# A change to a kernel

A Trainium2 kernel in Tile. Each change is traced through the code before it is run; then its result is given, and at the end why.

## The inputs

From the reference program:

~~~python
D_MODEL = 1024
BATCH = 1
SEQ = 512
DEPTH = 2
GRID_W = 64
CTX_LEN = 256
N_MOD = 6
N_BRANCH = 3
NORM_EPS = 1e-6
RNN_WIDTH = D_MODEL
RNN_BLOCKS = 16
RNN_BLOCK = RNN_WIDTH // RNN_BLOCKS
RNN_CONV = 4
RNN_PAD = (2, 1)
RNN_C = 8.0
ATTN_HEADS = 8
HEAD_DIM = 64
ATTN_WIDTH = ATTN_HEADS * 2 * HEAD_DIM
ROPE_PAIRS_AXIS = HEAD_DIM // 4
ROPE_BASE = 10000.0
Q_BLOCK = 128
CONV_WIDTH = D_MODEL
CONV_K = 31
CONV_PAD = ((CONV_K - 1) // 2, (CONV_K - 1) // 2)
D_FF = -(-8 * D_MODEL // (3 * 256)) * 256
OFF_RX = 0
OFF_K = OFF_RX + RNN_WIDTH
OFF_V = OFF_K + ATTN_WIDTH
CTX_COLS = OFF_V + ATTN_WIDTH
OFF_RG = CTX_COLS
OFF_Q = OFF_RG + RNN_WIDTH
OFF_CV = OFF_Q + ATTN_WIDTH
OFF_CG = OFF_CV + CONV_WIDTH
OFF_G = OFF_CG + CONV_WIDTH
IN_COLS = OFF_G + N_BRANCH * D_MODEL
kernel_name = 'hybrid_rglru_diffattn_conformer_dit'
~~~

The reference program's inputs, by name, type and shape:

~~~text
x: float32 [1, 512, 1024]
c: float32 [1, 1024]
ctx: float32 [1, 256, 1024]
c_ctx: float32 [1024]
w_mod: float32 [2, 1024, 6144]
b_mod: float32 [2, 6144]
g_norm1: float32 [2, 1024]
g_norm2: float32 [2, 1024]
w_in: float32 [2, 1024, 10240]
b_in: float32 [2, 10240]
rnn_conv_w: float32 [2, 4, 1024]
rnn_conv_b: float32 [2, 1024]
rnn_w_a: float32 [2, 2, 16, 64, 64]
rnn_b_a: float32 [2, 2, 1024]
rnn_w_x: float32 [2, 2, 16, 64, 64]
rnn_b_x: float32 [2, 2, 1024]
rnn_lambda: float32 [2, 2, 1024]
w_rnn_o: float32 [2, 1024, 1024]
lambda_qk: float32 [2, 4, 64]
g_subln: float32 [2, 128]
w_attn_o: float32 [2, 1024, 1024]
conv_dw_w: float32 [2, 31, 1024]
conv_dw_b: float32 [2, 1024]
conv_ln_g: float32 [2, 1024]
conv_ln_b: float32 [2, 1024]
w_conv_o: float32 [2, 1024, 1024]
w_out: float32 [2, 1024, 1024]
w_ffn_in: float32 [2, 1024, 5632]
w_ffn_out: float32 [2, 2816, 1024]
g_final: float32 [1024]
~~~

## The kernel

This version passes the check below. Parts that the changes do not touch are left out, as marked.

~~~python
import math
from contextlib import ExitStack
import concourse.bass as bass
import concourse.tile as tile
from concourse import bass_utils, mybir
from concourse.masks import make_identity
from concourse._compat import with_exitstack
F32 = mybir.dt.float32
F32R = mybir.dt.float32r
AF = mybir.ActivationFunctionType
ALU = mybir.AluOpType
AX = mybir.AxisListType
PSUM = bass.MemoryType.PSUM
DRAM = bass.MemoryType.DRAM
P = 128
D = 1024
NB = D // P
S = 512
C = 256
TA = S + C
SEG = [(0, S), (S, C)]
DEPTH = 2
EPS = 1e-6
DFF = 2816
CK = 31
O_RX, O_K, O_V, O_RG, O_Q, O_CV, O_CG, O_G = [i * D for i in range(8)]
PG1, PG2, PBIN, PCB, PDB, PGF = 0, 8, 16, 96, 104, 112
PCW, PBA, PBX, PLM, PLG, PLB, PSL = 128, 160, 176, 192, 208, 216, 224
# ... lines 29 to 34 stand in the diff
                       w_in, b_in, rnn_conv_w, rnn_conv_b, rnn_w_a, rnn_b_a, rnn_w_x, rnn_b_x, rnn_lambda, w_rnn_o,
                       lambda_qk, g_subln, w_attn_o, conv_dw_w, conv_dw_b, conv_ln_g, conv_ln_b, w_conv_o,
                       w_out, w_ffn_in, w_ffn_out, g_final, rope_c, rope_s, out, dbg=None):
    nc = tc.nc
    act, vec, pe, sy, gp = nc.scalar, nc.vector, nc.tensor, nc.sync, nc.gpsimd
    dbg = dbg or {}
    cp = ctx.enter_context(tc.tile_pool(name="cp", bufs=1))
    up = ctx.enter_context(tc.tile_pool(name="up", bufs=16))
    ap = ctx.enter_context(tc.tile_pool(name="ap", bufs=16))
    tp = ctx.enter_context(tc.tile_pool(name="tp", bufs=20))
    wp = ctx.enter_context(tc.tile_pool(name="wp", bufs=2))
    sp = ctx.enter_context(tc.tile_pool(name="sp", bufs=24))
    pp = ctx.enter_context(tc.tile_pool(name="pp", bufs=2, space=PSUM))
    dp = ctx.enter_context(tc.tile_pool(name="dp", bufs=1, space=DRAM))
    def ut():
        return up.tile([P, TA], F32R, tag="u", name="u")
    def at(dt=F32R):
        return ap.tile([P, TA], dt, tag="a", name="a")
    def tt(dt=F32):
        return tp.tile([P, 813], dt, tag="t", name="t")
    def ttr():
        return tt(F32R)
    def st(n=8):
        return sp.tile([P, 8], F32, tag="s", name="s")
    turn = [0]
    def sq():
        return pp.tile([P, 1024], F32, tag="sq", name="sq", bufs=2)
    def big():
        turn[0] = 0 if attn[0] else (turn[0] + 1) % 3
        return sq() if turn[0] else pp.tile([P, 1024], F32, tag="big", name="big", bufs=1)
    attn = [False]
    def small():
        return pp.tile([P, 512], F32, tag="small", name="small", bufs=2)
    def raw():
        return wp.tile([P, 1024], F32, tag="raw", name="raw", bufs=3)
    ident = cp.tile([P, P], F32, tag="ident", name="ident")
    make_identity(nc, ident)
    ones = cp.tile([P, P], F32, tag="ones", name="ones")
    gp.memset(ones, 1.0)
    meanv = cp.tile([P, 1], F32, tag="meanv", name="meanv")
    gp.memset(meanv, 1.0 / (32 * D))
    nmeanv = cp.tile([P, 1], F32, tag="nmeanv", name="nmeanv")
    gp.memset(nmeanv, -1.0 / (32 * D))
    epsv = cp.tile([P, 1], F32, tag="epsv", name="epsv")
# ... lines 79 to 81 left out
    gws = [cp.tile([P, 4, P], F32, tag=f"gw{i}", name=f"gw{i}") for i in range(2)]
# ... lines 83 to 85 left out
    thg = [[dp.tile([P, TA], F32, tag=f"thg{r}_{j}", name=f"thg{r}_{j}") for j in range(NB)] for r in range(3)]
    vsp = [dp.tile([P, TA], F32, tag=f"vsp{j}", name=f"vsp{j}") for j in range(NB)]
    part = [dp.tile([P, TA], F32, tag=f"part{j}", name=f"part{j}") for j in range(NB)]
# ... lines 89 to 98 left out
    def load_params(l):
# ... lines 100 to 125 left out
        ps = big()
# ... lines 127 to 134 left out
        r.sl = cp.tile([P, 1], F32, tag=f"sl{l}", name=f"sl{l}")
# ... lines 136 to 141 left out
        act.activation(w, ab, AF.Exp, scale=-1.0)
# ... lines 143 to 151 left out
        vec.scalar_tensor_tensor(q, q, 1.0, z, op0=ALU.add, op1=ALU.mult)
        vec.tensor_scalar(w, lm, -1.0, 0.0, op0=ALU.mult, op1=ALU.max)
        vec.scalar_tensor_tensor(q, q, 2.0, w, op0=ALU.mult, op1=ALU.add)
        r.c2 = cp.tile([P, 16], F32, tag=f"c2{l}", name=f"c2{l}")
        r.c4 = cp.tile([P, 16], F32, tag=f"c4{l}", name=f"c4{l}")
# ... lines 157 to 170 left out
        r.A = [cp.tile([P, 8, 2], F32, tag=f"A{l}{i}", name=f"A{l}{i}") for i in range(2)]
        return r
    def mod_steps(l, r, ch):
        ps = small()
# ... lines 175 to 181 left out
        ev = tt()
# ... lines 183 to 187 left out
        src = ps2[:, 0:256].rearrange("p (h q r) -> p h q r", h=2, q=4)
# ... lines 189 to 205 left out
    def drain(g):
        while True:
            try:
                next(g)
            except StopIteration as e:
                return e.value
    def wload(w, r0, nk, c0):
        rt = raw()
        n = nk * P
        sy.dma_start(rt[:, 0:n].rearrange("p (k c) -> p k c", c=P),
                     w[r0:r0 + n, c0:c0 + P].rearrange("(k p) c -> p k c", p=P))
        return rt
    def wsplit(rt, nk, later=None):
        n = nk * P
        hi = wp.tile([P, 1024], F32R, tag="whi", name="whi")
        lo = wp.tile([P, 1024], F32R, tag="wlo", name="wlo")
        act.copy(hi[:, 0:n], rt[:, 0:n])
        if later is None:
            vec.tensor_sub(lo[:, 0:n], rt[:, 0:n], hi[:, 0:n].bitcast(F32))
        else:
            later.append(lambda: vec.tensor_sub(lo[:, 0:n], rt[:, 0:n], hi[:, 0:n].bitcast(F32)))
        return hi, lo
    def kstep(ps, x, hi, lo, k, nk, segs):
        ws = slice(k * P, (k + 1) * P)
# ... lines 230 to 234 left out
    def gemm_steps(xs, w, r0, c0, segs):
        nk = len(xs)
        with tc.high_priority():
            hi, lo = wsplit(wload(w, r0, nk, c0), nk)
        ps = big()
        for k in range(nk):
            kstep(ps, xs[k], hi, lo, k, nk, segs)
            if k % 2 == 1 and k < nk - 1:
                yield 1
        tick()
        return ps
    def gemm(*args):
        return drain(gemm_steps(*args))
    def split(src, T, pool_tile, bias=0.0, scale=1.0):
        hi, lo = pool_tile(), pool_tile()
        if not isinstance(bias, float):
            act.activation(hi[:, 0:T], src, AF.Identity, bias=bias, scale=1.0)
            vec.scalar_tensor_tensor(lo[:, 0:T], src, bias, hi[:, 0:T].bitcast(F32), op0=ALU.add, op1=ALU.subtract)
        elif isinstance(scale, float) and scale == 1.0:
            act.copy(hi[:, 0:T], src)
            vec.tensor_sub(lo[:, 0:T], src, hi[:, 0:T].bitcast(F32))
        else:
            act.activation(hi[:, 0:T], src, AF.Identity, bias=0.0, scale=scale)
            vec.scalar_tensor_tensor(lo[:, 0:T], src, scale, hi[:, 0:T].bitcast(F32), op0=ALU.mult, op1=ALU.subtract)
        return hi, lo
    def colsum(fn, T, coef):
        segs = [s for s in SEG if s[0] < T]
        acc = big()
        for j in range(NB):
            b = fn(j)
            q = 32 * (j % 4)
            for s0, n in segs:
                pe.matmul(acc[q:q + 32, s0:s0 + n], ones[:, 0:32], b[:, s0:s0 + n], start=(j < 4), stop=(j >= 4))
        ev = tt()
        act.copy(ev[:, 0:T], acc[:, 0:T])
        ps = small()
        for b in range(T // P):
            pe.matmul(ps[:, b:b + 1], ev[:, b * P:(b + 1) * P], coef, start=True, stop=True)
        return ps[:, 0:T // P]
    def bcast(cols, T):
        ps = big()
        for b in range(T // P):
            dg = sp.tile([P, P], F32, tag="dg", name="dg", bufs=3)
            vec.tensor_scalar_mul(dg, ident, cols[:, b:b + 1])
            pe.matmul(ps[:, b * P:(b + 1) * P], ones, dg, start=True, stop=True)
        return ps
    def rstd_of(fn, T):
        ms = colsum(fn, T, meanv)
        n = T // P
        r = st()
        act.activation(r[:, 0:n], ms, AF.Sqrt, bias=epsv)
        r2 = st()
        vec.reciprocal(r2[:, 0:n], r[:, 0:n])
        return bcast(r2, T)
    def square(src, T):
        sq = tt()
        act.activation(sq[:, 0:T], src, AF.Square)
        return sq
    def norm_mod(h, T, r, i, segs):
        rs = rstd_of(lambda j: square(h[j][:, 0:T], T), T)
# ... lines 295 to 310 left out
    for tb in range(6):
        xr = raw()
# ... lines 313 to 323 left out
    drain(mod_steps(0, prm[0], 0))
    drain(mod_steps(0, prm[0], 1))
    sy.dma_start(cosT, rope_c)
    sy.dma_start(sinT, rope_s)
    for l in range(DEPTH):
        r = prm[l]
        co = l < DEPTH - 1
        T = TA if co else S
        segs = SEG if co else SEG[:1]
        def pb(off, b):
            i = PBIN + off // P + b
            return r.p[:, i:i + 1]
        def dump(name, ts, n):
            if name in dbg and l == dbg["l"]:
                for j, t in enumerate(ts):
                    o = t
                    if isinstance(t, tuple):
                        o = tt()
                        vec.tensor_add(o[:, 0:n], t[0][:, 0:n].bitcast(F32), t[1][:, 0:n].bitcast(F32))
                    sy.dma_start(dbg[name][j * P:(j + 1) * P, 0:n], o[:, 0:n])
        u = norm_mod(h, TA, r, 0, SEG)
        dump("u", u, TA)
        def gate_block(br, b):
            g = gemm(u, w_in[l], 0, O_G + br * D + b * P, segs)
            gs = tt()
            act.activation(gs[:, 0:T], g[:, 0:T], AF.Tanh, bias=pb(O_G + br * D, b), scale=0.5)
            sy.dma_start(thg[br][b][:, 0:T], gs[:, 0:T])
        def value_block(hd):
            v = gemm(u, w_in[l], 0, O_V + hd * P, SEG)
            vs = tt()
            act.activation(vs[:, 0:TA], v[:, 0:TA], AF.Identity, bias=pb(O_V, hd), scale=1.0)
            vt = big()
            for kb in range(6):
                pe.transpose(vt[:, kb * P:(kb + 1) * P], vs[:, kb * P:(kb + 1) * P], ident)
            vtm = tt()
            act.copy(vtm[:, 0:TA], vt[:, 0:TA])
            sy.dma_start(vsp[hd], vtm[:, 0:TA])
# ... lines 361 to 367 stand in the diff
                    f = q.pop(0)
                    f[0](*f[1:])
        if l == 0:
            background.extend(mod_steps(0, r, ch) for ch in (GA1, SH2, SC2, GA2))
        z = []
        for b in range(NB):
            cv = gemm(u, w_in[l], 0, O_CV + b * P, segs)
            cg = gemm(u, w_in[l], 0, O_CG + b * P, segs)
            cvs, th, zp = tt(), tt(), tt()
            act.activation(cvs[:, 0:T], cv[:, 0:T], AF.Identity, bias=pb(O_CV, b), scale=1.0)
            act.activation(th[:, 0:T], cg[:, 0:T], AF.Tanh, bias=pb(O_CG, b), scale=0.5)
            gp.memset(zp[:, 0:15], 0.0)
            gp.memset(zp[:, 527:542], 0.0)
            if co:
                gp.memset(zp[:, 798:813], 0.0)
            for s0, n in segs:
                d0 = 15 if s0 == 0 else 542
                vec.scalar_tensor_tensor(zp[:, d0:d0 + n], th[:, s0:s0 + n], 1.0, cvs[:, s0:s0 + n],
                                         op0=ALU.add, op1=ALU.mult)
            W = 783 if co else 512
            acc = tt()
            vec.tensor_scalar(acc[:, 0:W], zp[:, 0:W], r.p[:, PDW + b:PDW + b + 1], r.p[:, PDB + b:PDB + b + 1],
                              op0=ALU.mult, op1=ALU.add)
            for k in range(1, CK - 1):
                i = PDW + k * 8 + b
                vec.scalar_tensor_tensor(acc[:, 0:W], zp[:, k:k + W], r.p[:, i:i + 1], acc[:, 0:W],
                                         op0=ALU.mult, op1=ALU.add)
            k = CK - 1
            i = PDW + k * 8 + b
            zc = at(F32)
            for s0, n in segs:
                d0 = 0 if s0 == 0 else 527
# ... lines 400 to 516 stand in the diff
                _, stage, f = todo.pop(0)
                f()
                n -= 1
        def rope_split(hd, t, n):
            sw, hi, lo = tt(), ttr(), ttr()
            def swap(q):
                act.copy(sw[32 * q:32 * q + 32, 0:S], t[32 * (q ^ 1):32 * (q ^ 1) + 32, 0:S])
            todo.extend((hd, s, f) for s, f in [
                (0, lambda: swap(0)), (0, lambda: swap(1)), (0, lambda: swap(2)), (0, lambda: swap(3)),
                (1, lambda: vec.tensor_mul(t[:, 0:S], t[:, 0:S], cosT)),
                (1, lambda: vec.tensor_mul(sw[:, 0:S], sw[:, 0:S], sinT)),
                (1, lambda: vec.tensor_add(t[:, 0:S], t[:, 0:S], sw[:, 0:S])),
                (2, lambda: act.copy(hi[:, 0:n], t[:, 0:n])),
                (3, lambda: vec.tensor_sub(lo[:, 0:n], t[:, 0:n], hi[:, 0:n].bitcast(F32)))])
            return hi, lo
        def q_job(hd):
            def done(ps):
                qs = tt()
                act.activation(qs[:, 0:T], ps[:, 0:T], AF.Identity, bias=pb(O_Q, hd), scale=0.125)
                heads[hd] = [rope_split(hd, qs, T)]
            return u, w_in[l], 0, O_Q + hd * P, segs, None, done
        def k_job(hd):
            def done(ps):
                ks = tt()
# ... lines 541 to 586 stand in the diff
                        load(i + 3)
                    if k == 4 and los:
                        los.pop()()
                    if k == nk - 1:
                        done(ps)
                    yield 1
        def scores(hd, qt):
            qhl, khl = heads[hd][0:2]
            ksegs = SEG if qt < 4 else SEG[1:]
            k0 = ksegs[0][0]
            kw = TA - k0
            sps = [sq(), sq()]
            qsl = slice(qt * P, (qt + 1) * P)
            for s0, n in ksegs:
                for i, (qq, kk) in enumerate(((0, 0), (0, 1), (1, 0))):
                    for m in range(2):
                        mr = slice(64 * m, 64 * m + 64)
                        pe.matmul(sps[m][:, s0:s0 + n], qhl[qq][mr, qsl], khl[kk][mr, s0:s0 + n],
                                  start=(i == 0), stop=(i == 2))
            mx, sm, f = st(), st(), st()
            es = [tt(), tt()]
            def expo(m):
                act.activation(es[m][:, 0:kw], sps[m][:, k0:TA], AF.Exp, bias=mx[:, m:m + 1],
                               accum_out=sm[:, m:m + 1])
            def combine():
                vec.reciprocal(f[:, 0:2], sm[:, 0:2])
                vec.scalar_tensor_tensor(f[:, 2:3], f[:, 1:2], sm[:, 0:1], r.nl, op0=ALU.mult, op1=ALU.mult)
                vec.scalar_tensor_tensor(es[0][:, 0:kw], es[1][:, 0:kw], f[:, 2:3], es[0][:, 0:kw],
                                         op0=ALU.mult, op1=ALU.add)
# ... lines 616 to 630 left out
        def mix(hd, qt, wt, f, kw):
            vtm, osb, ssq = heads[hd][2:5]
            nk = kw // P
# ... lines 634 to 640 left out
            jk = sp.tile([P, P], F32, tag="dg", name="jk", bufs=3)
            act.activation(jk, oq, AF.Square, accum_out=ssq[:, qt:qt + 1])
        def head_norm(hd):
            osb, ssq = heads[hd][3:5]
            ms2, rr, t1 = st(), st(), st()
            ss = slice(0, nq)
            def one():
                vec.tensor_scalar(ms2[:, ss], ssq[:, ss], 1.0 / P, EPS, op0=ALU.mult, op1=ALU.add)
            def two():
                act.activation(rr[:, ss], ms2[:, ss], AF.Ln)
                act.activation(rr[:, ss], rr[:, ss], AF.Exp, scale=-0.5)
            def three():
                vec.tensor_mul(t1[:, ss], rr[:, ss], rr[:, ss])
                vec.scalar_tensor_tensor(t1[:, ss], t1[:, ss], -0.5, ms2[:, ss], op0=ALU.mult, op1=ALU.mult)
                vec.scalar_tensor_tensor(rr[:, ss], t1[:, ss], 1.5, rr[:, ss], op0=ALU.add, op1=ALU.mult)
                for qt in range(nq):
                    oq = osb[:, qt * P:(qt + 1) * P]
                    gp.tensor_scalar_mul(oq, oq, rr[:, qt:qt + 1])
            return [one, two, three, lambda: head_out(hd)]
        def head_out(hd):
            osb = heads[hd][3]
            hi, lo = at(), at()
            for g0, gn in ((0, 4), (4, 2)):
                if g0 >= nq:
                    break
                ot = small()
                for i in range(gn):
                    pe.transpose(ot[:, i * P:(i + 1) * P], osb[:, (g0 + i) * P:(g0 + i + 1) * P], ident)
                sl = slice(g0 * P, (g0 + gn) * P)
                act.activation(hi[:, sl], ot[:, 0:gn * P], AF.Identity, bias=0.0, scale=r.sl)
                vec.scalar_tensor_tensor(lo[:, sl], ot[:, 0:gn * P], r.sl, hi[:, sl].bitcast(F32),
# ... lines 672 to 684 stand in the diff
                share *= 5
# ... lines 686 to 692 stand in the diff
            nonlocal done_steps
            while done_steps + 0.5 < n and next(side, None) is not None:
# ... lines 695 to 705 stand in the diff
                    hd, qt = it
                    if qt == 0:
                        while len(heads.get(hd, ())) < 2:
                            fill_to(done_steps + 1)
                        while todo and todo[0][0] <= hd:
                            flush(1)
                        vtm = tt()
                        sy.dma_start(vtm[:, 0:TA], vsp[hd])
                        heads[hd] += [vtm, tt(), st()]
                    if i in (0, 1):
                        act.preload_act_table_set("natural_log_exp_and_others")
                    w, f, kw, expo1, combine = scores(hd, qt)
                    cur = (it, w, f, kw)
                    flush(2)
                fill_to(due[i][0])
                if before is None:
                    expo1()
                    combine()
                else:
# ... lines 725 to 749 stand in the diff
                ss = slice(s0, s0 + n)
                vec.scalar_tensor_tensor(dst[:, ss], ps[:, ss], r.mod[:, ga * 8 + j, v:v + 1], old[:, ss],
                                         op0=ALU.mult, op1=ALU.add)
        h = []
        for j in range(NB):
            hj = tt()
            sy.dma_start(hj[:, 0:T], hres[j][:, 0:T])
            ps = gemm(ms, w_out[l], 0, j * P, segs)
            resid(hj, ps, hj, GA1, j)
            h.append(hj)
        dump("h1", h, T)
        u = norm_mod(h, T, r, 1, segs)
        parts = [(0, 8), (8, 7), (15, 7)]
        if l == 0:
            prm.append(load_params(1))
            background.extend(mod_steps(1, prm[1], ch) for ch in range(6))
        def ffn_in(f):
            g = gemm(u, w_ffn_in[l], 0, f * P, segs)
            p = gemm(u, w_ffn_in[l], 0, DFF + f * P, segs)
            s = tt()
            act.activation(s[:, 0:T], g[:, 0:T], AF.Silu)
            vec.tensor_mul(s[:, 0:T], p[:, 0:T], s[:, 0:T])
            return s
        pend = []
        for pi, (f0, fn) in enumerate(parts):
            fs = [split(s[:, 0:T], T, at) for s in pend]
            for f in range(f0 + len(pend), f0 + fn):
                fs.append(split(ffn_in(f)[:, 0:T], T, at))
# ... lines 778 to 786 left out
    rs = rstd_of(lambda j: square(h[j][:, 0:S], S), S)
# ... lines 788 to 791 left out
        ps = small()
# ... lines 793 to 811 left out
def kernel(**inputs):
# ... lines 813 to 820 left out
    for name in _INS + ['rope_c', 'rope_s']:
        a = _np.ascontiguousarray(consts[name] if name in consts else inputs[name])
        arrays[f"in_{name}_dram"] = a
        args.append(nc.dram_tensor(f"in_{name}_dram", a.shape, _mybir.dt.from_np(a.dtype), kind="ExternalInput").ap())
    for i, (shape, dtype) in enumerate(_OUTS):
        dt = _mybir.dt.from_np(_np.dtype(dtype))
        args.append(nc.dram_tensor(f"out_{i}_dram", shape, dt, kind="ExternalOutput").ap())
# ... lines 828 to 832 left out
~~~

## The check

Each version is built for the chip and then run in the instruction-level simulator with its race detector on. The run must end, and the outputs must be finite and agree with the reference within bounds. A version can fail by a data race, a semaphore race, a deadlock, NaN or inf, wrong values, a read of memory that it has not written, or a refusal by the build. The simulator fills memory that was never written with NaN and refuses most reads of bytes that still belong to an earlier tile. Tile gives a tile its slot at its first write; tiles of one tag take their slots in the order in which the code first writes them, while other ready work may be reordered; a deadlock over slots is found when the kernel is built. The race detector takes semaphore waits and drains, with what follows from them, as order. Queue order serves between TensorE's matmuls and transposes, except in the row-tile case below; on another engine it does not order a compute instruction's write after an earlier compute instruction's read, whatever the distance. It also counts as data races, when nothing orders them, two engines on one PSUM bank and 32-partition quadrant, reads included; two matmuls from different row tiles of one tiling mode into one bank and quadrant; and two Pool instructions in which different Q7 cores both read or both write the same 16 partitions, the cores being counted from each operand's start partition. A wait on an engine's compute instruction covers its earlier compute instructions. Most reads of SBUF or PSUM bytes last written under another tensor's name are refused, padding included.

## Change 1, to the kernel above

~~~diff
--- before.py
+++ after.py
@@ -29,6 +29,9 @@
 PDW, PBM = 256, 512
 NP = 560
 LEAD = 12
+FILL = [[3, 3, 3, 3, 3, 3, 2, 2, 4, 2], [3, 3, 3, 3, 3, 3, 2, 2, 4, 2]]
+FILL_RNN = [[0, 0, 0, 1, 1, 1, 1, 0], [0, 0, 0, 1, 1, 1, 1, 0]]
+GELU = math.sqrt(2.0 / math.pi)
 SH1, SC1, GA1, SH2, SC2, GA2 = range(6)
 @with_exitstack
 def kernel_body(ctx: ExitStack, tc: tile.TileContext, x, c, ctxt, c_ctx, w_mod, b_mod, g_norm1, g_norm2,
@@ -361,7 +364,7 @@
         fill = []
         for b in range(NB):
             fill += [(value_block, b), (gate_block, 2, b), (gate_block, 0, b)]
-        fill_a = [(gate_block, 1, b) for b in range(NB)]
+        fill += [(gate_block, 1, b) for b in range(NB)]
         def filler(q, n=1):
             for _ in range(n):
                 if q:
@@ -400,117 +403,251 @@
                 vec.scalar_tensor_tensor(zc[:, s0:s0 + n], zp[:, d0 + k:d0 + k + n], r.p[:, i:i + 1],
                                          acc[:, d0:d0 + n], op0=ALU.mult, op1=ALU.add)
             z.append(zc)
-            filler(fill, 3 if b < 4 else 2)
-        def layer_norm():
-            mu = colsum(lambda j: z[j], T, nmeanv)
+            filler(fill, FILL[l][b])
+        ac, ar, aa, ms, held = [], [], [], [], []
+        early, late, heads, todo = [], [], {}, []
+        nq = T // P
+        def wide():
+            return pp.tile([P, 1024], F32, tag="big", name="big", bufs=1)
+        def norm_lane():
             n = T // P
-            mc = st()
-            act.copy(mc[:, 0:n], mu)
-            mb = bcast(mc, T)
+            acc, ev, mc, rs = [], [], st(), st()
+            def add(j, src):
+                q = 32 * (j % 4)
+                if j == 0:
+                    acc.append(wide())
+                for s0, w in segs:
+                    pe.matmul(acc[-1][q:q + 32, s0:s0 + w], ones[:, 0:32], src[:, s0:s0 + w],
+                              start=(j < 4), stop=(j >= 4))
+            def evac():
+                ev.append(tt())
+                act.copy(ev[-1][:, 0:T], acc[-1][:, 0:T])
+            def turn(coef):
+                acc.append(small())
+                for b in range(n):
+                    pe.matmul(acc[-1][:, b:b + 1], ev[-1][:, b * P:(b + 1) * P], coef, start=True, stop=True)
+            def mean():
+                act.copy(mc[:, 0:n], acc[-1][:, 0:n])
+            def spread(cols):
+                acc.append(wide())
+                for b in range(n):
+                    dg = sp.tile([P, P], F32, tag="dg", name="dg", bufs=3)
+                    vec.tensor_scalar_mul(dg, ident, cols[:, b:b + 1])
+                    pe.matmul(acc[-1][:, b * P:(b + 1) * P], ones, dg, start=True, stop=True)
+            sqs = {}
+            def center(j):
+                vec.tensor_add(z[j][:, 0:T], z[j][:, 0:T], acc[-1][:, 0:T])
+                sqs[j] = tt()
+                act.activation(sqs[j][:, 0:T], z[j][:, 0:T], AF.Square)
+            def root():
+                act.activation(rs[:, 0:n], acc[-1][:, 0:n], AF.Sqrt, bias=epsv)
+                vec.reciprocal(rs[:, 0:n], rs[:, 0:n])
+            n1 = {}
+            def silu(j):
+                n1[j] = tt()
+                vec.tensor_mul(n1[j][:, 0:T], z[j][:, 0:T], acc[-1][:, 0:T])
+                act.activation(n1[j][:, 0:T], n1[j][:, 0:T], AF.Silu, bias=r.p[:, PLB + j:PLB + j + 1],
+                               scale=r.p[:, PLG + j:PLG + j + 1])
+            def parts(j):
+                ac.append(split(n1.pop(j)[:, 0:T], T, at))
+            head = [lambda j=j: add(j, z[j]) for j in range(NB - 1)]
+            tail = [lambda: add(NB - 1, z[NB - 1]), None, evac, None, lambda: turn(nmeanv), None, mean, None,
+                    lambda: spread(mc), None]
+            for j in range(NB + 2):
+                if j < NB:
+                    tail.append(lambda j=j: center(j))
+                if j == 2:
+                    tail += [None] * NB
+                if j > 1:
+                    tail.append(lambda j=j: add(j - 2, sqs.pop(j - 2)))
+            tail += [None, evac, None, lambda: turn(meanv), None, root, None, None, None, lambda: spread(rs), None]
             for j in range(NB):
-                vec.tensor_add(z[j][:, 0:T], z[j][:, 0:T], mb[:, 0:T])
-            rs = rstd_of(lambda j: square(z[j][:, 0:T], T), T)
+                tail += [lambda j=j: silu(j), lambda j=j: parts(j)]
+            return head, tail
+        class Block:
+            pass
+        blocks = {}
+        def rx_job(b):
+            k = blocks[b] = Block()
+            k.gw = gws[b % 2]
+            def start():
+                for g, wsrc in ((0, rnn_w_a), (2, rnn_w_x)):
+                    for e in range(2):
+                        sy.dma_start(k.gw[64 * e:64 * e + 64, g:g + 2, 64 * e:64 * e + 64],
+                                     wsrc[l, :, 2 * b + e].rearrange("d i o -> i d o"))
+            def cw(i):
+                return r.p[:, PCW + i * 8 + b:PCW + i * 8 + b + 1]
+            def done(rx):
+                xp = k.xp = tt()
+                gp.memset(xp[:, 0:2], 0.0)
+                gp.memset(xp[:, 514:516], 0.0)
+                gp.memset(xp[:, 772:773], 0.0)
+                act.activation(xp[:, 2:514], rx[:, 0:S], AF.Identity, bias=pb(O_RX, b), scale=1.0)
+                act.activation(xp[:, 516:772], rx[:, S:TA], AF.Identity, bias=pb(O_RX, b), scale=1.0)
+            def one():
+                k.a0 = tt()
+                vec.tensor_scalar(k.a0[:, 0:770], k.xp[:, 0:770], cw(0), r.p[:, PCB + b:PCB + b + 1],
+                                  op0=ALU.mult, op1=ALU.add)
+            def tap(i):
+                vec.scalar_tensor_tensor(k.a0[:, 0:770], k.xp[:, i:770 + i], cw(i), k.a0[:, 0:770],
+                                         op0=ALU.mult, op1=ALU.add)
+            def last(s0, n):
+                if s0 == 0:
+                    k.xr = tt()
+                d0 = 0 if s0 == 0 else 514
+                vec.scalar_tensor_tensor(k.xr[:, s0:s0 + n], k.xp[:, d0 + 3:d0 + 3 + n], cw(3), k.a0[:, d0:d0 + n],
+                                         op0=ALU.mult, op1=ALU.add)
+                if s0:
+                    del k.a0, k.xp
+            def after(rx):
+                done(rx)
+                early.extend([one, lambda: tap(1), lambda: tap(2), lambda: last(*SEG[0]), lambda: last(*SEG[1])])
+            return u, w_in[l], 0, O_RX + b * P, SEG, start, after
+        def rg_job(b):
+            k = blocks[b]
+            def done(rg):
+                k.ge = tt()
+                act.activation(k.ge[:, 0:T], rg[:, 0:T], AF.Identity, bias=pb(O_RG, b), scale=1.0)
+                early.extend([g1, g2, g3, g4, g5])
+                late.extend(late_steps(b))
+            def g1():
+                k.gx = tt()
+                vec.tensor_mul(k.gx[:, 0:T], k.ge[:, 0:T], k.ge[:, 0:T])
+            def g2():
+                vec.tensor_scalar(k.gx[:, 0:T], k.gx[:, 0:T], GELU * 0.044715, GELU, op0=ALU.mult, op1=ALU.add)
+            def g3():
+                vec.tensor_mul(k.gx[:, 0:T], k.gx[:, 0:T], k.ge[:, 0:T])
+            def g4():
+                act.activation(k.gx[:, 0:T], k.gx[:, 0:T], AF.Tanh)
+            def g5():
+                vec.scalar_tensor_tensor(k.ge[:, 0:T], k.gx[:, 0:T], 1.0, k.ge[:, 0:T], op0=ALU.add, op1=ALU.mult)
+                del k.gx
+            return u, w_in[l], 0, O_RG + b * P, segs, None, done
+        def late_steps(b):
+            k = blocks[b]
+            k.th, k.ti, k.al, k.tl = [None] * 2, [None] * 2, [None] * 2, [None] * 2
+            A = slice(0, TA)
+            def gate(g):
+                k.ps = wide()
+                for s0, n in SEG:
+                    pe.matmul(k.ps[:, s0:s0 + n], k.gw[:, g, :], k.xr[:, s0:s0 + n], start=True, stop=True)
+            def bend(to, d, base):
+                to[d] = tt()
+                hb = r.p[:, base + d * 8 + b:base + d * 8 + b + 1]
+                act.activation(to[d][:, A], k.ps[:, A], AF.Tanh, bias=hb, scale=0.5)
+                del k.ps
+            def t_log(d):
+                c2 = r.c2[:, d * 8 + b:d * 8 + b + 1]
+                k.tl[d] = tt()
+                act.activation(k.tl[d][:, A], k.th[d][:, A], AF.Tanh, bias=c2, scale=c2)
+            def decay(d):
+                c2 = r.c2[:, d * 8 + b:d * 8 + b + 1]
+                k.al[d] = tt()
+                act.activation(k.al[d][:, A], k.th[d][:, A], AF.Exp, bias=c2, scale=c2)
+            def decay2(d):
+                c4 = r.c4[:, d * 8 + b:d * 8 + b + 1]
+                act.activation(k.th[d][:, A], k.th[d][:, A], AF.Exp, bias=c4, scale=c4)
+            def t_in(d):
+                vec.scalar_tensor_tensor(k.ti[d][:, A], k.ti[d][:, A], 1.0, k.xr[:, A], op0=ALU.add, op1=ALU.mult)
+                if d:
+                    del k.xr
+            def expm1(d):
+                vec.scalar_tensor_tensor(k.tl[d][:, A], k.th[d][:, A], 1.0, k.tl[d][:, A], op0=ALU.add, op1=ALU.mult)
+                k.th[d] = None
+            def root(d):
+                act.activation(k.tl[d][:, A], k.tl[d][:, A], AF.Sqrt, scale=-0.25)
+            def b_in_(d):
+                vec.tensor_mul(k.ti[d][:, A], k.ti[d][:, A], k.tl[d][:, A])
+            def scan(d, ctx_part):
+                hh, al, ti = k.tl[d], k.al[d], k.ti[d]
+                s0, n = SEG[1 if ctx_part else 0]
+                sl = slice(s0, s0 + n)
+                if d == 0:
+                    init = 0.0 if ctx_part else hh[:, TA - 1:TA]
+                    vec.tensor_tensor_scan(hh[:, sl], al[:, sl], ti[:, sl], init, op0=ALU.mult, op1=ALU.add)
+                else:
+                    init = 0.0 if ctx_part else hh[:, S:S + 1]
+                    vec.tensor_tensor_scan(hh[:, sl][:, ::-1], al[:, sl][:, ::-1], ti[:, sl][:, ::-1], init,
+                                           op0=ALU.mult, op1=ALU.add)
+                if not ctx_part:
+                    k.al[d] = k.ti[d] = None
+            def join():
+                vec.tensor_add(k.tl[0][:, 0:T], k.tl[0][:, 0:T], k.tl[1][:, 0:T])
+                k.tl[1] = None
+            def gated():
+                o = k.tl[0]
+                vec.scalar_tensor_tensor(o[:, 0:T], o[:, 0:T], 0.5, k.ge[:, 0:T], op0=ALU.mult, op1=ALU.mult)
+                del k.ge
+            def out():
+                if b < 2:
+                    held.append(k)
+                else:
+                    parts(k)
             res = []
-            for j in range(NB):
-                n1 = tt()
-                vec.tensor_mul(n1[:, 0:T], z[j][:, 0:T], rs[:, 0:T])
-                act.activation(n1[:, 0:T], n1[:, 0:T], AF.Silu, bias=r.p[:, PLB + j:PLB + j + 1],
-                               scale=r.p[:, PLG + j:PLG + j + 1])
-                res.append(split(n1[:, 0:T], T, at))
+            for d in range(2):
+                res += [lambda d=d: gate(d), lambda d=d: bend(k.th, d, PBA), None,
+                        lambda d=d: gate(2 + d), lambda d=d: bend(k.ti, d, PBX),
+                        lambda d=d: t_log(d), lambda d=d: decay(d), lambda d=d: decay2(d),
+                        lambda d=d: t_in(d), lambda d=d: expm1(d)]
+            res += [lambda: root(0), lambda: root(1)]
+            for d in range(2):
+                res += [lambda d=d: b_in_(d), lambda d=d: scan(d, True), lambda d=d: scan(d, False)]
+            return res + [join, gated, out]
+        def parts(k):
+            ar.append(split(k.tl[0][:, 0:T], T, at))
+            k.tl[0] = None
+        def c_job(b):
+            ld = []
+            def start():
+                ld.append(tt())
+                sy.dma_start(ld[0][:, 0:T], thg[2][b][:, 0:T])
+            def done(ps):
+                g = ld.pop()
+                vec.scalar_tensor_tensor(g[:, 0:T], g[:, 0:T], 1.0, ps[:, 0:T], op0=ALU.add, op1=ALU.mult)
+                sy.dma_start(part[b][:, 0:T], g[:, 0:T])
+                if b == NB - 1:
+                    while held:
+                        parts(held.pop(0))
+            return ac, w_conv_o[l], 0, b * P, segs, start, done
+        def r_job(b):
+            ld = []
+            def start():
+                for src in (thg[0][b], part[b]):
+                    t = tt()
+                    sy.dma_start(t[:, 0:T], src[:, 0:T])
+                    ld.append(t)
+            def done(ps):
+                g, pr = ld
+                vec.scalar_tensor_tensor(g[:, 0:T], g[:, 0:T], 1.0, ps[:, 0:T], op0=ALU.add, op1=ALU.mult)
+                vec.tensor_add(g[:, 0:T], g[:, 0:T], pr[:, 0:T])
+                sy.dma_start(part[b][:, 0:T], g[:, 0:T])
+                ld.clear()
+            return ar, w_rnn_o[l], 0, b * P, segs, start, done
+        def gate_job(br, b):
+            def done(ps):
+                gs = tt()
+                act.activation(gs[:, 0:T], ps[:, 0:T], AF.Tanh, bias=pb(O_G + br * D, b), scale=0.5)
+                sy.dma_start(thg[br][b][:, 0:T], gs[:, 0:T])
+            return u, w_in[l], 0, O_G + br * D + b * P, segs, None, done
+        def value_job(hd):
+            def done(v):
+                vs = tt()
+                act.activation(vs[:, 0:TA], v[:, 0:TA], AF.Identity, bias=pb(O_V, hd), scale=1.0)
+                def turn():
+                    vt = wide()
+                    for kb in range(6):
+                        pe.transpose(vt[:, kb * P:(kb + 1) * P], vs[:, kb * P:(kb + 1) * P], ident)
+                    vtm = tt()
+                    act.copy(vtm[:, 0:TA], vt[:, 0:TA])
+                    sy.dma_start(vsp[hd], vtm[:, 0:TA])
+                early.extend([None, None, turn])
+            return u, w_in[l], 0, O_V + hd * P, SEG, None, done
+        def fill_jobs(n):
+            res = []
+            for _ in range(min(n, len(fill))):
+                f = fill.pop(0)
+                res.append(value_job(f[1]) if f[0] is value_block else gate_job(*f[1:]))
             return res
-        ac = layer_norm()
-        filler(fill, len(fill))
-        dump("zc", ac, T)
-        ms = []
-        def project_steps(ys, w, br, stage):
-            for b in range(NB):
-                g = tt()
-                sy.dma_start(g[:, 0:T], thg[br][b][:, 0:T])
-                if stage > 0:
-                    pr = tt()
-                    sy.dma_start(pr[:, 0:T], part[b][:, 0:T])
-                ps = yield from gemm_steps(ys, w, 0, b * P, segs)
-                o = g
-                vec.scalar_tensor_tensor(o[:, 0:T], g[:, 0:T], 1.0, ps[:, 0:T], op0=ALU.add, op1=ALU.mult)
-                if stage > 0:
-                    vec.tensor_add(o[:, 0:T], o[:, 0:T], pr[:, 0:T])
-                if stage < 2:
-                    sy.dma_start(part[b][:, 0:T], o[:, 0:T])
-                else:
-                    ms.append(split(o[:, 0:T], T, ut, scale=0.5))
-                yield 1
-        def rnn_block(b):
-            gw = gws[b % 2]
-            for g, wsrc in ((0, rnn_w_a), (2, rnn_w_x)):
-                for e in range(2):
-                    sy.dma_start(gw[64 * e:64 * e + 64, g:g + 2, 64 * e:64 * e + 64],
-                                 wsrc[l, :, 2 * b + e].rearrange("d i o -> i d o"))
-            rx = gemm(u, w_in[l], 0, O_RX + b * P, SEG)
-            xp = tt()
-            gp.memset(xp[:, 0:2], 0.0)
-            gp.memset(xp[:, 514:516], 0.0)
-            gp.memset(xp[:, 772:773], 0.0)
-            act.activation(xp[:, 2:514], rx[:, 0:S], AF.Identity, bias=pb(O_RX, b), scale=1.0)
-            act.activation(xp[:, 516:772], rx[:, S:TA], AF.Identity, bias=pb(O_RX, b), scale=1.0)
-            a0, xr = tt(), tt()
-            def cw(k):
-                return r.p[:, PCW + k * 8 + b:PCW + k * 8 + b + 1]
-            vec.tensor_scalar(a0[:, 0:770], xp[:, 0:770], cw(0), r.p[:, PCB + b:PCB + b + 1], op0=ALU.mult, op1=ALU.add)
-            for k in (1, 2):
-                vec.scalar_tensor_tensor(a0[:, 0:770], xp[:, k:770 + k], cw(k), a0[:, 0:770], op0=ALU.mult, op1=ALU.add)
-            for s0, n in SEG:
-                d0 = 0 if s0 == 0 else 514
-                vec.scalar_tensor_tensor(xr[:, s0:s0 + n], xp[:, d0 + 3:d0 + 3 + n], cw(3), a0[:, d0:d0 + n],
-                                         op0=ALU.mult, op1=ALU.add)
-            rg = gemm(u, w_in[l], 0, O_RG + b * P, segs)
-            ge = tt()
-            act.activation(ge[:, 0:T], rg[:, 0:T], AF.Gelu_apprx_tanh, bias=pb(O_RG, b), scale=1.0)
-            hs = []
-            for d in range(2):
-                def gate(g, hb):
-                    ps = big()
-                    for s0, n in SEG:
-                        pe.matmul(ps[:, s0:s0 + n], gw[:, g, :], xr[:, s0:s0 + n], start=True, stop=True)
-                    th = tt()
-                    act.activation(th[:, 0:TA], ps[:, 0:TA], AF.Tanh, bias=hb, scale=0.5)
-                    return th
-                cc = d * 8 + b
-                th = gate(d, r.p[:, PBA + cc:PBA + cc + 1])
-                ti = gate(2 + d, r.p[:, PBX + cc:PBX + cc + 1])
-                c2, c4 = r.c2[:, cc:cc + 1], r.c4[:, cc:cc + 1]
-                al, tl = tt(), tt()
-                act.activation(al[:, 0:TA], th[:, 0:TA], AF.Exp, bias=c2, scale=c2)
-                act.activation(tl[:, 0:TA], th[:, 0:TA], AF.Tanh, bias=c2, scale=c2)
-                act.activation(th[:, 0:TA], th[:, 0:TA], AF.Exp, bias=c4, scale=c4)
-                vec.scalar_tensor_tensor(tl[:, 0:TA], th[:, 0:TA], 1.0, tl[:, 0:TA], op0=ALU.add, op1=ALU.mult)
-                act.activation(tl[:, 0:TA], tl[:, 0:TA], AF.Sqrt, scale=-0.25)
-                vec.scalar_tensor_tensor(ti[:, 0:TA], ti[:, 0:TA], 1.0, xr[:, 0:TA], op0=ALU.add, op1=ALU.mult)
-                vec.tensor_mul(ti[:, 0:TA], ti[:, 0:TA], tl[:, 0:TA])
-                hh = tl
-                if d == 0:
-                    vec.tensor_tensor_scan(hh[:, S:TA], al[:, S:TA], ti[:, S:TA], 0.0, op0=ALU.mult, op1=ALU.add)
-                    vec.tensor_tensor_scan(hh[:, 0:S], al[:, 0:S], ti[:, 0:S], hh[:, TA - 1:TA],
-                                           op0=ALU.mult, op1=ALU.add)
-                else:
-                    vec.tensor_tensor_scan(hh[:, S:TA][:, ::-1], al[:, S:TA][:, ::-1], ti[:, S:TA][:, ::-1], 0.0,
-                                           op0=ALU.mult, op1=ALU.add)
-                    vec.tensor_tensor_scan(hh[:, 0:S][:, ::-1], al[:, 0:S][:, ::-1], ti[:, 0:S][:, ::-1],
-                                           hh[:, S:S + 1], op0=ALU.mult, op1=ALU.add)
-                hs.append(hh)
-            o = hs[0]
-            vec.tensor_add(o[:, 0:T], o[:, 0:T], hs[1][:, 0:T])
-            vec.tensor_mul(o[:, 0:T], o[:, 0:T], ge[:, 0:T])
-            return split(o[:, 0:T], T, at)
-        ar = [rnn_block(0)]
-        drain(project_steps(ac, w_conv_o[l], 2, 0))
-        for b in range(1, NB):
-            ar.append(rnn_block(b))
-            if b % 2 == 1:
-                filler(fill_a)
-        dump("ar", ar, T)
-        nq = T // P
-        heads, aa = {}, []
-        todo = []
         def flush(n):
             stage = None
             while todo and n > 0 and stage in (None, todo[0][1]):
@@ -541,46 +678,31 @@
                 act.activation(ks[:, 0:TA], ps[:, 0:TA], AF.Identity, bias=pb(O_K, hd), scale=1.0)
                 heads[hd].append(rope_split(hd, ks, TA))
             return u, w_in[l], 0, O_K + hd * P, SEG, None, done
-        def r_job(b):
-            ld = []
-            def start():
-                for src in (thg[0][b], part[b]):
-                    t = tt()
-                    sy.dma_start(t[:, 0:T], src[:, 0:T])
-                    ld.append(t)
-            def done(ps):
-                g, pr = ld
-                vec.scalar_tensor_tensor(g[:, 0:T], g[:, 0:T], 1.0, ps[:, 0:T], op0=ALU.add, op1=ALU.mult)
-                vec.tensor_add(g[:, 0:T], g[:, 0:T], pr[:, 0:T])
-                sy.dma_start(part[b][:, 0:T], g[:, 0:T])
-            return ar, w_rnn_o[l], 0, b * P, segs, start, done
-        def g_job(b):
-            def done(ps):
-                gs = tt()
-                act.activation(gs[:, 0:T], ps[:, 0:T], AF.Tanh, bias=pb(O_G + D, b), scale=0.5)
-                sy.dma_start(thg[1][b][:, 0:T], gs[:, 0:T])
-            return u, w_in[l], 0, O_G + D + b * P, segs, None, done
         def product_stream(jobs):
             raws, ws = {}, {}
             def load(i):
                 if i < len(jobs) and i not in raws:
-                    raws[i] = wload(*jobs[i][1:2], jobs[i][2], len(jobs[i][0]), jobs[i][3])
+                    raws[i] = wload(*jobs[i][1:2], jobs[i][2], NB, jobs[i][3])
             def prep(i):
                 if i < len(jobs) and i not in ws:
                     load(i)
-                    ws[i] = wsplit(raws[i], len(jobs[i][0]), los)
+                    ws[i] = wsplit(raws[i], NB, los)
             los = []
             prep(0)
             los.pop()()
             load(1)
             load(2)
             for i, (xs, w, r0, c0, sg, start, done) in enumerate(jobs):
+                if i in marks:
+                    marks[i]()
                 if start:
                     start()
                 hi, lo = ws[i]
-                ps = big()
-                nk = len(xs)
+                ps = big() if i >= first else sq()
+                nk = NB
                 for k in range(nk):
+                    while len(xs) <= k:
+                        pop(norm or late)
                     kstep(ps, xs[k], hi, lo, k, nk, sg)
                     if k == 2:
                         prep(i + 1)
@@ -672,13 +794,26 @@
                                          op0=ALU.mult, op1=ALU.subtract)
             aa.append((hi, lo))
         tiles = [(hd, qt) for hd in range(NB) for qt in range(nq)]
-        jobs = [q_job(0), k_job(0)] + [r_job(b) for b in range(NB)]
+        n_conv, n_norm = FILL[l][NB:]
+        jobs, marks, due_late = fill_jobs(n_conv), {}, []
+        with_norm = len(jobs)
+        jobs += [rx_job(0), rg_job(0)] + fill_jobs(n_norm) + [rx_job(1), rg_job(1)]
+        due_late.append(len(jobs))
+        jobs += [c_job(b) for b in range(NB)]
+        due_late.append(len(jobs))
+        for b in range(2, NB):
+            jobs += [rx_job(b), rg_job(b)]
+            due_late.append(len(jobs))
+            jobs += fill_jobs(FILL_RNN[l][b])
+        jobs += [q_job(0), k_job(0)]
+        first = len(jobs)
+        due_late.append(first)
+        jobs += [r_job(b) for b in range(NB)]
         for hd in range(1, NB):
             jobs += [q_job(hd), k_job(hd)]
-        jobs += [g_job(f[2]) for f in fill_a]
-        fill_a.clear()
+        jobs += fill_jobs(len(fill))
         n_steps = 8 * len(jobs)
-        due, at_step = [], 16.0
+        due, at_step = [], 8.0 * first
         for hd, qt in tiles:
             share = 16 / nq if co is False else (1.75 if qt < 4 else 4.5)
             if hd == 0:
@@ -686,7 +821,6 @@
             due.append((at_step + 0.3 * share + LEAD, at_step + share + LEAD))
             at_step += share
         due.append((n_steps, n_steps))
-        attn[0] = True
         side = product_stream(jobs)
         done_steps = 0
         def fill_to(n):
@@ -695,11 +829,36 @@
                 done_steps += 1
         def nothing():
             pass
+        def pop(lane):
+            f = lane.pop(0)
+            if f is not None:
+                f()
         with tc.manual_schedule(engines={mybir.EngineType.PE, mybir.EngineType.Activation, mybir.EngineType.DVE}):
-            fill_to(16 + LEAD)
+            norm_head, norm = norm_lane()
+            while norm_head:
+                pop(norm_head)
+            while done_steps < 8 * first:
+                fill_to(done_steps + 1)
+                if early:
+                    pop(early)
+                if done_steps > 8 * with_norm and norm:
+                    pop(norm)
+                elif late and done_steps > 8 * with_norm:
+                    end = min(8 * d for d in due_late + [n_steps] if 8 * d > done_steps)
+                    for _ in range(-(-len(late) // (end - done_steps))):
+                        pop(late)
+                flush(1)
+            while early:
+                pop(early)
+            while late:
+                pop(late)
+            dump("zc", ac, T)
+            dump("ar", ar, T)
+            attn[0] = True
+            fill_to(8 * first + LEAD)
             while todo:
                 flush(9)
-            before, late = None, []
+            before, after = None, []
             for i, it in enumerate(tiles + [None]):
                 cur, expo1, combine = None, nothing, nothing
                 if it is not None:
@@ -725,25 +884,42 @@
                     (bh, bq), w, f, kw = before
                     wt = turn_weights(w, kw, expo1)
                     combine()
-                    if late:
-                        late.pop(0)()
+                    if after:
+                        after.pop(0)()
                     flush(2)
                     fill_to(due[i][1])
                     mix(bh, bq, wt, f, kw)
-                    if late:
-                        late.pop(0)()
+                    if after:
+                        after.pop(0)()
                     if bq == nq - 1:
-                        late = head_norm(bh)
-                        late.pop(0)()
+                        after = head_norm(bh)
+                        after.pop(0)()
                     flush(2)
                 before = cur
             fill_to(n_steps)
             while todo:
                 flush(9)
-            while late:
-                late.pop(0)()
+            while after:
+                after.pop(0)()
         attn[0] = False
         dump("aa", aa, T)
+        def project_steps(ys, w, br, stage):
+            for b in range(NB):
+                g = tt()
+                sy.dma_start(g[:, 0:T], thg[br][b][:, 0:T])
+                if stage > 0:
+                    pr = tt()
+                    sy.dma_start(pr[:, 0:T], part[b][:, 0:T])
+                ps = yield from gemm_steps(ys, w, 0, b * P, segs)
+                o = g
+                vec.scalar_tensor_tensor(o[:, 0:T], g[:, 0:T], 1.0, ps[:, 0:T], op0=ALU.add, op1=ALU.mult)
+                if stage > 0:
+                    vec.tensor_add(o[:, 0:T], o[:, 0:T], pr[:, 0:T])
+                if stage < 2:
+                    sy.dma_start(part[b][:, 0:T], o[:, 0:T])
+                else:
+                    ms.append(split(o[:, 0:T], T, ut, scale=0.5))
+                yield 1
         drain(project_steps(aa, w_attn_o[l], 1, 2))
         def resid(dst, ps, old, ga, j):
             for v, (s0, n) in enumerate(segs):
~~~

### Trace

1. Hunks in order.
 - Constants FILL, FILL_RNN and GELU are added.
 - `fill` now takes the eight branch-1 gates; `fill_a` goes.
 - `filler(fill, FILL[l][b])` replaces 3/2. `layer_norm`, `rnn_block` and the early `project_steps` give way to `norm_lane` (tags big, small, t, a, s, dg), `rx_job`/`rg_job`/`late_steps` (gws, tags t, a and big), `c_job`, `r_job`, `gate_job` and `value_job`.
 - `product_stream` takes its PSUM from `sq()` below `first` and pops lanes when `xs` is short.
 - The job list, `due_late` and `first` are new.
 - The driver loop interleaves stream, early, norm and late steps. The attention list `late` becomes `after`.
 - `project_steps` moves behind attention.

2. Fill counts. The first eight entries of FILL sum to 3*6+2+2 = 22. `fill` has 24 + 8 = 32 entries, and value 7 is entry 21, the last one consumed by `filler`. `n_conv` = 4 takes entries 22 to 25, `n_norm` = 2 takes 26 and 27, and FILL_RNN[2:] sums to 4 for 28 to 31. All 32 are used once. Could `value_job`'s `vt = wide()` take the single "big" slot while the norm accumulator is still open? No value entry is left after entry 21, so that closure never runs.

3. PSUM space. sq has 2 slots of 4 KiB, big 1 of 4 KiB, small 2 of 2 KiB: 16 KiB per partition, as before. The stream uses `sq()` while i < first, so it does not compete for "big". Job `first` starts only in `fill_to(8 * first + LEAD)`, after `attn[0] = True`, since the generator is lazy.

4. Job positions. 4 fills, rx0, rg0, 2 fills, rx1, rg1 make 10 jobs (80 steps). c_job 0 to 7 end at job 18 (144 steps). `with_norm` = 4, so norm pops begin at done_steps 33.
 The tail holds 10 entries, then 8 centers + 8 Nones + 8 adds = 24, then 11, then 16: 61 in all. By step 80, 48 are popped, which is silu 0, parts 0 and silu 1 beyond the first 45. At c_job(0), k=2 meets `while len(xs) <= k: pop(norm or late)` and pops parts 2. By k=7 all of `ac` exists. The stream always finds its operands.

5. Late lane. One block gives 10*2 + 2 + 6 + 3 = 31 entries, so blocks 0 and 1 give 62, popped between about 88 and 144 with `end` = 144. At done_steps 143 the divisor is 1 and everything left is popped, so both blocks are in `held` before c_job(7) runs `parts(held.pop(0))`. The order of `ar` is 0, 1, 2 and so on.
 Is gws[b % 2] overwritten before its gates are traced? rx_job(2) starts at step 144, after block 0 is done. rx_job(b+2) starts after the due point of block b+1, by which all of block b is popped. The line `due_late.append(len(jobs))` closes it.

6. Tag "a" (16). z holds 8. After parts(j), 2(j+1) are taken by ac and 7-j z tiles remain: j+9, at most 16. The held splits come after the last c_job matmul is issued. Tag "t" (20): the RNN phase has 8 late tiles, xr and ge of block b, and xp, a0, xr, ge, gx of block b+1, plus gate transients, about 17. No cycle shows in these counts.

7. Norm lane, first half. `add(j, z[j])` for j = 0..7 opens `acc[0] = wide()` at j=0. The quadrants are 0, 32, 64, 96, with start at j<4 and stop at j>=4. Each quadrant is started once and accumulated once, so all 128 partitions are written before `evac` reads `acc[-1]`. `turn(nmeanv)` appends a small tile, `mean` reads it, and `spread(mc)` appends a wide tile W1 of full width. W1 holds the broadcast negative mean. This half is sound.

8. Norm lane, centering. Is `acc[-1]` still W1 for every `center(j)`? The loop `for j in range(NB + 2)` builds this order:
 j=0: center(0). j=1: center(1). j=2: center(2), eight Nones, add(0, sqs 0). j=3: center(3), add(1). And on to j=7: center(7), add(5); j=8: add(6); j=9: add(7).
 `add` with j=0 executes `acc.append(wide())`, a new tile W2. `center` reads late-bound: `vec.tensor_add(z[j][:, 0:T], z[j][:, 0:T], acc[-1][:, 0:T])`. So center(0..2) read W1, and center(3) to center(7) read W2.

9. State of W2 at center(3). "big" has bufs=1, so W2 takes the bytes of W1 once center(2), the last reader of W1, is over. Nothing reads W1 later, so there is no slot cycle. The only write to W2 so far is `pe.matmul(acc[-1][q:q + 32, ...])` with q = 0: partitions 0 to 31, columns 0..511 and 512..767. center(3) reads all 128 partitions. Partitions 32 to 127 of W2 are unwritten under its name and still hold W1's broadcast. The read is traced before add(1), which would write partitions 32 to 63. Tile orders the read after add(0) and before add(1), so the order is fixed and the case is no race.
 The Vector read from PSUM is legal in itself; the Trainium skill's PSUM page lets VectorE read PSUM. The fault lies in whose bytes they are.

10. Could something else stop the kernel earlier? In a build-time slot cycle, add(0) would need sqs[0], which center(0) made from W1. add(0) waits for center(2), already earlier on the Vector queue, and center(3) waits for add(0). No edge goes back. The conv phase before it only changes filler counts. Even without the refusal, z[3..7] would receive partial sums of squares instead of the negative mean, so values would be wrong as well.

11. Remaining places. The Gelu rewrite is 0.5*x*(1+tanh(GELU*(x+0.044715x^3))): g2 gives GELU*(0.044715x^2+1), g3 multiplies by x, g5 forms (1+t)*x, and `gated` supplies 0.5. `expm1`, `root` and the scans match the removed arithmetic, and scan(d, True) precedes scan(d, False). c_job(b) writes `part[b]` before r_job(b) reads it, and thg[2][7] is written by the first fill job.

12. Ranking. The read of W2 in center(3) is certain on every schedule and arises in layer 0. Wrong values would follow only if that read were allowed. The forecast is a refused read of bytes that this tile never wrote and that belong to the earlier "big" tile.

Verdict before the run: it reads memory that it has not written, or goes out of bounds (chance of passing: 3 in 100).

### Result

The version read memory that it had not written, or went out of bounds.

~~~text
RuntimeError: Attempt to read data for psum tensor big_3898 (id: 80) accessed memory that's potentially conflicting with
  - big_3767 (line 411, id: 78)
~~~

## Trying a fix

Steps 8 and 9 found this fault: big_3898 is W2 and big_3767 is W1, whose allocation at line 411 is the `return` in `wide`. The repair tried here finishes every `center` before `add(0)` opens W2; a captured W1 would need its one slot while W2 waits.

~~~diff
--- before.py
+++ after.py
@@ -454,11 +454,11 @@
             tail = [lambda: add(NB - 1, z[NB - 1]), None, evac, None, lambda: turn(nmeanv), None, mean, None,
                     lambda: spread(mc), None]
-            for j in range(NB + 2):
+            for j in range(2 * NB):
                 if j < NB:
                     tail.append(lambda j=j: center(j))
-                if j == 2:
+                if j == NB:
                     tail += [None] * NB
-                if j > 1:
-                    tail.append(lambda j=j: add(j - 2, sqs.pop(j - 2)))
+                if j >= NB:
+                    tail.append(lambda j=j: add(j - NB, sqs.pop(j - NB)))
             tail += [None, evac, None, lambda: turn(meanv), None, root, None, None, None, lambda: spread(rs), None]
             for j in range(NB):
~~~

All eight centers now read W1, and W2 is opened after its last reader, then written in all four quadrants before `evac`. The lane keeps 61 entries, so later positions stand. Eight squares instead of about three stay live; with block 0's tiles and transients that makes about 13 to 15 of 20 "t" slots. The remaining risk is a later fault in the late lane or in the left-out background work, which the first error would have hidden. Chance of passing: 77 in 100.

The patched version passed the check.

The run confirms that the refusal is gone and that the check finds no later fault behind it; the patched version was not run on a chip. The patch cures the fault: every `center` reads the mean before the next tile opens. It gives up the overlap of the squares' sums with the later centers and holds up to eight squares. The forecast's 13 to 15 "t" slots is an estimate that the pass does not prove.

## Why change 1 failed

The rule that decides the case is the checker's: most reads of bytes last written under another tensor's name are refused, and this Vector read is one of them. The message shows the refusal; the order of the reads and writes comes from the code.

Before the change, `layer_norm` kept the broadcast mean under its own name, `mb`, and traced all the additions of it before `rstd_of` opened an accumulator.

A chip would be harmed too (not run): center(3) adds sums of squares in partitions 0 to 31, center(4) in 0 to 63, center(5) in 0 to 95, and centers 6 and 7 everywhere.

The trace in hindsight. Steps 8 and 9 decided it. Steps 6 and 10 are partly false. Step 6 counts too many "t" tiles: `expm1(0)` drops th[0] before the first `gate` of the second direction, so at most 7 late tiles of a block are live at once, and xp and a0 are dropped before gx is made; its conclusion stands. Step 10: "z[3..7] would receive partial sums of squares instead of the negative mean". At center(3) only partitions 0 to 31 would; 32 to 127 still hold the broadcast negative mean. All 128 are spoiled only at centers 6 and 7. The wrong values named there share this cause, and the patched version is free of them. Recounted and right: 22 filler entries, 61 tail entries, 48 norm pops by step 80, 31 late entries per block, 16 "a" slots. The patched version keeps the tail at 61, and its pass bears out that slots, job order and gws hold under the check.

To carry over. When straight code is cut into interleaved closures that share a "latest tile" such as `acc[-1]`, write out the flattened order and check that no closure appends a new tile before the last reader of the old one has run.
